# A change to a kernel

A Trainium2 kernel in Tile for eight cores. Each change is traced through the code before it is run; then its result is given, and at the end why.

## The inputs

From the reference program:

~~~python
D_MODEL = 1024
BATCH = 1
SEQ = 1024
DEPTH = 2
HEAD_DIM = 64
SWA_HEADS = 8
SWA_KV_HEADS = 2
SWA_WINDOW = 128
SWA_BLOCK = SWA_WINDOW
RWKV_HEADS = 8
RWKV_DIM = RWKV_HEADS * HEAD_DIM
RWKV_W_LORA = 64
RWKV_A_LORA = 64
RWKV_G_LORA = 128
RWKV_GN_EPS = 64e-5
NSA_HEADS = 16
NSA_KV_HEADS = 4
CMP_LEN = 32
CMP_STRIDE = 16
CMP_HIDDEN = 256
SEL_LEN = 64
N_SEL = 8
NSA_WINDOW = 256
NSA_QBLOCK = 64
N_BRANCH = 3
D_FF = 2816
CONV_WIDTH = 3
NORM_EPS = 1e-6
N_EVEN = (DEPTH + 1) // 2
N_ODD = DEPTH // 2
SWA_Q_COLS = SWA_HEADS * HEAD_DIM
SWA_KV_COLS = SWA_KV_HEADS * HEAD_DIM
SWA_COLS = SWA_Q_COLS + 2 * SWA_KV_COLS
RWKV_SPLITS = (RWKV_DIM, RWKV_DIM, RWKV_DIM, RWKV_W_LORA, RWKV_A_LORA, RWKV_G_LORA)
RWKV_COLS = sum(RWKV_SPLITS)
HY_COLS = SWA_COLS + RWKV_COLS
HY_OUT = SWA_Q_COLS + RWKV_DIM
NSA_KV_COLS = NSA_KV_HEADS * HEAD_DIM
NSA_SPLITS = (NSA_HEADS * HEAD_DIM,) + (NSA_KV_COLS,) * 6 + (NSA_HEADS * N_BRANCH,)
NSA_COLS = sum(NSA_SPLITS)
~~~

The reference program's inputs, by name, type and shape, before any split over the cores:

~~~text
x: bfloat16 [1, 1024, 1024]
mix_pre_g: bfloat16 [2, 1024]
mix_post_g: bfloat16 [2, 1024]
ffn_pre_g: bfloat16 [2, 1024]
ffn_post_g: bfloat16 [2, 1024]
hy_w_in: bfloat16 [1, 1024, 2560]
hy_w_out: bfloat16 [1, 1024, 1024]
swa_sinks: bfloat16 [1, 8]
rwkv_mu: bfloat16 [1, 1792]
rwkv_w0: bfloat16 [1, 512]
rwkv_w2: bfloat16 [1, 64, 512]
rwkv_a0: bfloat16 [1, 512]
rwkv_a2: bfloat16 [1, 64, 512]
rwkv_g2: bfloat16 [1, 128, 512]
rwkv_k_k: bfloat16 [1, 512]
rwkv_k_a: bfloat16 [1, 512]
rwkv_r_k: bfloat16 [1, 8, 64]
rwkv_ln_g: bfloat16 [1, 512]
rwkv_ln_b: bfloat16 [1, 512]
nsa_w_in: bfloat16 [1, 1024, 2608]
nsa_w_out: bfloat16 [1, 1024, 1024]
nsa_cmp_pos_k: bfloat16 [1, 32, 64]
nsa_cmp_w1_k: bfloat16 [1, 32, 64, 256]
nsa_cmp_w2_k: bfloat16 [1, 256, 64]
nsa_cmp_pos_v: bfloat16 [1, 32, 64]
nsa_cmp_w1_v: bfloat16 [1, 32, 64, 256]
nsa_cmp_w2_v: bfloat16 [1, 256, 64]
ffn_w_up: bfloat16 [2, 1024, 5632]
ffn_conv_w: bfloat16 [2, 3, 2816]
ffn_conv_b: bfloat16 [2, 2816]
ffn_w_down: bfloat16 [2, 2816, 1024]
~~~

## The kernel

This version passes the check below. Parts that the changes do not touch are left out, as marked.

~~~python
import contextlib
import numpy as np
import ml_dtypes
from concourse import mybir
import concourse.bass as bass
from concourse.kernels.custom_comms import mesh
from concourse.replica_groups import PhysicalAddress, get_dma_mask_from_physical, logical_to_physical_core_id
BF = mybir.dt.bfloat16
F32 = mybir.dt.float32
I32 = mybir.dt.int32
ACT = mybir.ActivationFunctionType
ALU = mybir.AluOpType
AX = mybir.AxisListType.X
GROUPS = [list(range(8))]
ds = bass.ds
NEG = -1e30
SELV = 3e38
def input_shard_spec():
    return {"x": (None, ("core_a", "core_b", "hbm"), None)}
def _bf(a):
    return np.asarray(a, np.float32).astype(ml_dtypes.bfloat16)
def _tables():
# ... lines 23 to 41 left out
    t["mlow"] = _bf(np.tile((same & (s > u)).astype(np.float32), (1, 4)))
# ... lines 43 to 77 left out
    for g in range(4):
        for r in range(4):
            sl = np.float32(2.0 ** (-8.0 * (4 * g + r + 1) / 16))
            s1 = np.float32(_bf(sl))
            s2 = np.float32(_bf(sl - s1))
            s3 = np.float32(_bf(sl - s1 - s2))
            for a, v in enumerate((s1, s2, s3)):
                qc[g, a + 1, :, r] = v
                qc[g, a + 4, :, r] = v
# ... lines 87 to 120 left out
def kernel(tc, ins, outs):
    nc = tc.nc
    V, S, G, PE, SY = nc.vector, nc.scalar, nc.gpsimd, nc.tensor, nc.sync
# ... lines 124 to 127 left out
    with tc.sbuf_pool(name="st", bufs=1) as st, tc.sbuf_pool(name="w1", bufs=1) as wp, \
# ... lines 129 to 131 left out
        def PM():
            return [pb.tile([128, 512], F32, tag="b", name="psm") for _ in range(2)]
        def PB(shape, dt=F32):
            phase["n"] += 1
            nb = phase["nb"]
            pool = phase["b"] if phase["n"] % (nb + 2) < nb else pb
            return pool.tile(shape, dt, tag="b", name="psb")
        def PD(shape, dt=F32):
            return phase["d"].tile(shape, dt, tag="d", name="psd")
        @contextlib.contextmanager
        def psum(nb, nd):
            with contextlib.ExitStack() as es:
                phase.update(n=0, nb=nb, b=es.enter_context(tc.psum_pool(name="pq", bufs=nb)) if nb else None,
                             d=es.enter_context(tc.psum_pool(name="pd", bufs=nd)) if nd else None)
                yield
        def load_const(n, dt, pre=None, parts=None):
            a = tabs[n]
            src = a[:, :] if pre is None else a[ds(pre, 1)].rearrange("o p f -> p (o f)")
            t = st.tile([src.shape[0], src.shape[1]], dt, name="c_" + n)
            SY.dma_start(out=t[:], in_=src)
            return t
        def mm(out, l, r, a=True, z=True):
            return PE.matmul(out, l, r, start=a, stop=z)
        x = st.tile([128, 1024], F32, name="xres")
        xb = tp.tile([128, 1024], BF, name="xb", tag="b2k", bufs=4)
        SY.dma_start(out=xb[:], in_=ins["x"][0])
        def row_bc(ap, n, name, pool=tp, tag=None):
            t = pool.tile([128, n], BF, name=name, tag=tag or name)
            SY.dma_start(out=t[:], in_=ap.to_broadcast([128, n]) if False else ap.partition_broadcast(128))
            return t
        def grow(nm, l):
            return row_bc(ins[nm][l], 1024, "grow", wp, tag="gpre" if "pre" in nm else "gpost")
        g_mix_pre = grow("mix_pre_g", 0)
        pz = wp.tile([128, 512], BF, name="pz", tag="gpost")
        V.memset(pz[:], 0.0)
        with tc.psum_pool(name="pwu", bufs=1) as pwu:
            pw0 = pwu.tile([128, 512], F32, name="pw0")
# ... lines 169 to 171 left out
        w_in = wp.tile([128, 8, 652], BF, tag="w_up", name="w_in")
        hw = ins["hy_w_in"][0].rearrange("(n p) c -> p n c", p=128)
        g4 = pid // 4
        def win(o, src, n=64):
            return SY.dma_start(out=w_in[:, :, o:o + n], in_=hw[:, :, ds(src, n)])
# ... lines 177 to 182 left out
        w2a = st.tile([128, 64], BF, name="w2a")
# ... lines 184 to 186 left out
        NCOL = 12
        cb16 = st.tile([128, NCOL], BF, name="cb16")
        G.memset(cb16[:], 0.0)
        cols = st.tile([128, NCOL], F32, name="cols")
        omu = st.tile([128, 4], F32, name="omu")
        half = st.tile([128, 2], F32, name="half")
        oka = st.tile([128, 1], F32, name="oka")
        nka = st.tile([128, 1], F32, name="nka")
        b2r = st.tile([128, 2], BF, name="b2r")
        geps = st.tile([128, 1], F32, name="geps")
# ... lines 197 to 199 left out
        def load_cols(dep):
            def put(out, src):
                order(S.dma_start(out=out, in_=src), dep)
            one_ = lambda a: a.rearrange("(p o) -> p o", o=1)
            mu = ins["rwkv_mu"][0]
            m2 = mu[0:1024].rearrange("(h c) -> h c", h=2)
            put(cb16[:, 2:4], mu[1536:1792].rearrange("(c p) -> p c", c=2))
            put(cb16[:, 0:1], m2[:, ds(pac * 64, 64)].unsqueeze(2))
            for c, n in ((4, "rwkv_w0"), (5, "rwkv_a0"), (6, "rwkv_k_k"), (7, "rwkv_k_a")):
                put(cb16[:, c:c + 1], ins[n][0][ds(pac * 64, 64)].unsqueeze(0).to_broadcast([2, 64]).unsqueeze(2))
            put(cb16[64:128, 1:2], one_(mu[ds(1024 + pac * 64, 64)]))
            put(cb16[:, 8:9], ins["rwkv_r_k"][0][ds(pac, 1)].to_broadcast([2, 64]).unsqueeze(2))
            put(cb16[:, 9:10], ins["swa_sinks"][0][ds(pac, 1)].partition_broadcast(128))
# ... lines 213 to 218 left out
        def sync_after(inst, dep):
            tc.add_manual_dep(inst.ins, dep.ins.name,
                              mybir.DependencyInfo(mybir.DependencyClass.Sync, mybir.DependencyReason.DATA),
                              reason="bulk load order")
        def load_wout(src, split, deps=None):
            t = wp.tile([128, 8, 1024], BF, tag="w_out", name="w_out")
            if split:
                for e in range(2):
                    SY.dma_start(out=t[64 * e:64 * e + 64, :, :],
                                 in_=src[512 * e:512 * e + 512, :].rearrange("(n p) c -> p n c", p=64))
            else:
                d = SY.dma_start(out=t[:], in_=src.rearrange("(n p) c -> p n c", p=128))
                if deps is not None:
                    deps.append(d)
            return t
        def load_dn(l, i, deps=None):
            dn = ins["ffn_w_down"][l].rearrange("(r q) c -> q r c", r=8)
            n = 128 if i < 2 else 96
            t = wp.tile([128, 8, 1024], BF, tag="w_out" if i == 2 else "w_dn%d" % i, name="w_dn%d" % i)
            d = SY.dma_start(out=t[0:n], in_=dn[128 * i:128 * i + n])
            if deps is not None:
                deps.append(d)
            return t
        def load_ffn(l, deps=None):
# ... lines 243 to 245 left out
            wu = wp.tile([128, 8, 704], BF, tag="w_up", name="w_up")
            SY.dma_start(out=wu[:, :, 0:352], in_=up[:, :, ds(pid * 352, 352)])
            SY.dma_start(out=wu[:, :, 352:704], in_=up[:, :, ds(2816 + pid * 352, 352)])
            cv16 = wp.tile([128, 3, 4], BF, tag="cv16", name="cv16")
            cv = wp.tile([128, 3, 4], F32, tag="cv", name="cv")
# ... lines 251 to 263 left out
        eps = st.tile([128, 1], F32, name="eps")
        V.memset(eps[:], 1e-6)
        one = st.tile([128, 1], F32, name="one")
        V.memset(one[:], 1.0)
        loaded = [S.preload_act_table_set("natural_log_exp_and_others")]
        def rsqrt(v, n):
            ti = tp.tile([128, 8], I32, name="rs_i")
            y = tp.tile([128, 3, 8], F32, name="rs_y")
            a = tp.tile([128, 2, 8], F32, name="rs_a")
# ... lines 273 to 281 left out
        def halves(ss, src, ns=(0, 1), after=None):
            for n in ns:
                junk = tp.tile([128, 512], BF, name="junk")
                i = S.activation(junk[:], src(n), ACT.Square, accum_out=ss[:, n:n + 1])
                if after is not None:
                    order(i, after)
        def H(t, n):
            return t[:, 512 * n:512 * n + 512]
        def order(inst, dep):
            tc.add_manual_dep(inst.ins, dep.ins.name,
                              mybir.DependencyInfo(mybir.DependencyClass.NoSync, mybir.DependencyReason.DATA),
                              reason="table order")
        def table(name, dep):
            d = S.preload_act_table_set(name)
            order(d, dep)
            loaded[0] = d
        def act(out, src, func, **kw):
            i = S.activation(out, src, func, **kw)
            if loaded[0] is not None:
                order(i, loaded[0])
            return i
        def inv_rms(src, bias, scale=1.0 / 1024):
            l = tp.tile([128, 1], F32, name="q_l")
            r = tp.tile([128, 1], F32, name="q_r")
            act(l[:], src, ACT.Ln, scale=scale, bias=bias)
            return r, act(r[:], l[:], ACT.Exp, scale=-0.5)
        def prep(g, src=None, after=None):
            src = x if src is None else src
            ss = tp.tile([128, 2], F32, name="ssA")
            halves(ss, lambda n: H(src, n), after=after)
            A = tp.tile([128, 1], F32, name="sA")
            V.tensor_tensor(out=A[:], in0=ss[:, 0:1], in1=ss[:, 1:2], op=ALU.add)
            xg = tp.tile([128, 1024], BF, name="xg", tag="xg", bufs=1)
            for n in range(2):
                (V if src is not x else G).tensor_tensor(out=H(xg, n), in0=H(src, n), in1=H(g, n), op=ALU.mult)
            return A, xg
        evac, vevac = [], []
        def spread(srcs, nwarm, pw=None):
            mine = tp.tile([128, 8, 128], BF, name="mine", bufs=1)
            with tc.psum_pool(name="pt", bufs=4) as ptp, contextlib.ExitStack() as es:
                for c in range(4):
                    pt = ptp.tile([128, 2, 128], F32, name="pt")
# ... lines 324 to 331 left out
                if pw is None:
                    pw = es.enter_context(tc.psum_pool(name="pw", bufs=1)).tile([128, 512], F32, name="pw")
                for _ in range(nwarm):
                    mm(pw[:, 0:256], ident[:], mine[:, 0:2, :])
            hT = [wp.tile([128, 8, 2, 128], BF, tag="hT%d" % c, name="hT%d" % c) for c in range(4)]
# ... lines 337 to 343 left out
        def diag(r, r2=None):
            dg = tp.tile([128, 128], BF, name="dg")
            if r2 is None:
                V.tensor_scalar(out=dg[:], in0=ident[:], scalar1=r[:], scalar2=None, op0=ALU.mult)
            else:
                lastdg[0] = V.tensor_scalar(out=dg[:], in0=ident[:], scalar1=r[:], scalar2=r2[:], op0=ALU.mult, op1=ALU.mult)
            return dg
        def gather_first(pre):
            A, xg = pre
            r, ri = inv_rms(A[:], eps[:])
            table("exp_and_others", ri)
            return spread([(xg, diag(r))], 26), ri, evac[-1]
        lastmm = [None]
        HALVES = ((0, 512), (512, 1024))
        PIECES = ((0, 512), (512, 768), (768, 1024))
        def out_proj(pm, lhs, w):
            for a, b in PIECES:
                for kk in range(8):
                    lastmm[0] = mm(pm[a // 512][:, a % 512:a % 512 + b - a], lhs(kk), w[:, kk, a:b], kk == 0, kk == 7)
        def cross(pm, g_post, pre, g_next, func, PIECES=PIECES, nwarm=12):
            mg = tp.tile([128, 1024], F32, name="mg", tag="f4k")
            np_ = len(PIECES)
            ss = tp.tile([128, np_], F32, name="ss")
            h = tp.tile([128, 2], F32, name="q_h")
            with contextlib.ExitStack() as es:
                if g_next is not None:
                    A, xg = pre
                    mgg = tp.tile([128, 1024], BF, name="mgg", tag="b2k", bufs=4)
                    sb = tp.tile([128, np_], F32, name="sb")
                    sc = tp.tile([128, np_], F32, name="sc")
                    Ab = tp.tile([128, 1], F32, name="q_A")
                    V.tensor_scalar(out=Ab[:], in0=A[:], scalar1=1.0 / 1024, scalar2=1e-6, op0=ALU.mult, op1=ALU.add)
                    pw = es.enter_context(tc.psum_pool(name="pw", bufs=1)).tile([128, 512], F32, name="pw")
# ... lines 377 to 379 left out
                for j, (a, b) in enumerate(PIECES):
                    src = pm[a // 512][:, a % 512:a % 512 + b - a]
                    junk = tp.tile([128, 512], BF, name="junk")
                    S.activation(junk[:, 0:b - a], src, ACT.Square, accum_out=ss[:, j:j + 1])
                    V.tensor_tensor(out=mg[:, a:b], in0=src, in1=g_post[:, a:b], op=ALU.mult)
                    if j == 0 and np_ == 2:
                        V.tensor_scalar(out=h[:, 1:2], in0=ss[:, 0:1], scalar1=1.0 / 1024, scalar2=1e-6,
                                        op0=ALU.mult, op1=ALU.add)
                    if j == 1 and np_ == 3:
                        V.tensor_tensor(out=h[:, 0:1], in0=ss[:, 0:1], in1=ss[:, 1:2], op=ALU.add)
                        V.tensor_scalar(out=h[:, 1:2], in0=h[:, 0:1], scalar1=1.0 / 1024, scalar2=1e-6,
# ... lines 391 to 395 left out
                    junk = tp.tile([128, 512], BF, name="junk")
                    S.activation(junk[:, 0:b - a], mg[:, a:b], ACT.Square, accum_out=sc[:, j:j + 1])
                    jk = tp.tile([128, 512], BF, name="junkv")
# ... lines 399 to 403 left out
                t = tp.tile([128, 6], F32, name="q_t")
# ... lines 405 to 415 left out
                d2 = tp.tile([128, 128], BF, name="dg")
# ... lines 417 to 425 left out
        def fl(t):
            return t[:].rearrange("p a b -> p (a b)")
        def proj(ps, w, c0, m, hT, part=None):
            for c in (range(4) if part is None else (part,)):
                for hf in range(2):
                    for k in range(2):
                        mm(ps[0:m, hf, :], w[:, 2 * c + k, c0:c0 + m], hT[c][:, 4 * hf:4 * hf + 4, k, :],
                           c + k == 0, c == 3 and k == 1)
        def proj2(w, hT, c0, c1, m=128):
            ps = [PD([128, 2, 512]), PD([128, 2, 512])]
            for part in range(4):
                for p_, c in zip(ps, (c0, c1)):
                    proj(p_, w, c, m, hT, part)
            return ps
        def layer0(hT):
            stage = contextlib.ExitStack()
            with tc.sbuf_pool(name="l0", bufs=1) as L, tc.sbuf_pool(name="l0t", bufs=2) as lt, stage:
                stage.enter_context(psum(0, 3))
                TAGS = dict(thw="u1", Apa="u1", tha="u2", Apb="u2", ld="u3", ATa="u3", Lc="u4", ATb="u4",
                            lo="u5", Xa="u5", vT="u6", Xb="u6")
                def T(shape, name, dt=BF):
                    return L.tile(shape, dt, name=name, tag=TAGS.get(name, name))
                def project(c0):
                    p_ = PD([128, 2, 512])
                    proj(p_, w_in, c0, 128, hT)
                    return p_
                def shifted(p_, ci, name):
                    ta = tp.tile([128, 1024], F32, name="ta", tag="f4k")
                    tb = tp.tile([128, 1024], F32, name="tb", tag="f4k")
                    S.activation(ta[:], fl(p_), ACT.Copy, scale=omu[:, ci:ci + 1])
                    S.activation(tb[:], fl(p_), ACT.Copy, scale=cols[:, ci:ci + 1])
                    o = T([128, 1024], name)
                    G.tensor_tensor(out=o[:, 1:1024], in0=ta[:, 1:1024], in1=tb[:, 0:1023], op=ALU.add)
                    G.tensor_copy(o[:, 0:1], ta[:, 0:1])
                    return o
                ps, ps_lo = proj2(w_in, hT, 0, 384)
                t1 = tp.tile([128, 1024], F32, name="t1", tag="f4k")
# ... lines 463 to 467 left out
                t1 = tp.tile([128, 1024], F32, name="t1", tag="f4k")
# ... lines 469 to 518 left out
                EP = T([128, 8, 65], "EP")
                G.memset(EP[:, :, 0:1], 1.0)
                S.activation(EP[:, :, 1:65], v8(Lc), ACT.Exp)
                EN = T([128, 512], "EN")
                S.activation(EN[:], Lc[:], ACT.Exp, scale=-1.0)
                EC = T([128, 8], "EC", F32)
# ... lines 525 to 528 left out
                AR = T([128, 4, 2, 128], "AR")
# ... lines 530 to 568 left out
                X = [T([128, 8, 128], "Xa"), T([128, 8, 128], "Xb")]
# ... lines 570 to 572 left out
                def chunk(h, lhs, j, dst, m, eng):
                    hr = slice(64 * h, 64 * h + 64)
                    p_ = PB([128, 4, 128])
                    for q in range(4):
                        mm(p_[:, q, :], lhs[hr, 128 * q:128 * q + 128], AR[hr, q, j, :])
                    o = dst[:, 4 * h:4 * h + 4, :]
                    if eng is V:
                        V.tensor_tensor(out=o, in0=p_[:], in1=m, op=ALU.mult)
                    else:
                        S.activation(o, p_[:], ACT.Copy)
                        G.tensor_tensor(out=o, in0=o, in1=m, op=ALU.mult)
# ... lines 584 to 616 left out
                def side_gate():
                    gl = gl_sh
                    ti_ = S.activation(gl[:], gl[:], ACT.Tanh, scale=0.5)
                    table("natural_log_exp_and_others", ti_)
                    G.tensor_scalar(out=gl[:], in0=gl[:], scalar1=0.5, scalar2=0.5, op0=ALU.mult, op1=ALU.add)
                    sg["g"] = gl
                gt = T([128, 8, 64], "gt")
                bon = T([128, 2, 4], "bon", F32)
                def side_bonus():
                    pg = PB([128, 8, 64])
                    for i in range(8):
                        mm(pg[:, i, :], sg["g"][:, 128 * i:128 * i + 128], g2[:])
                    S.activation(gt[:], pg[:], ACT.Copy)
                    rkk = T([128, 512], "rkk")
                    G.tensor_tensor(out=rkk[:], in0=kp[:], in1=r[:], op=ALU.mult)
                    pbo = PB([128, 4, 2])
                    for q in range(4):
                        mm(pbo[:, q, :], rkk[:, 128 * q:128 * q + 128], b2r[:])
                    V.tensor_copy(bon[:].rearrange("p h q -> p q h"), pbo[:])
# ... lines 636 to 638 left out
                def side_diag():
                    G.tensor_tensor(out=dE[:], in0=ident[0:64, 0:64].unsqueeze(1).to_broadcast([64, 16, 64]),
                                    in1=ECj[:].rearrange("p a b -> p (a b)").unsqueeze(2).to_broadcast([64, 16, 64]),
                                    op=ALU.mult)
                def side_affine():
                    lb = lambda t: t[:].unsqueeze(1).to_broadcast([128, 8, 64])
                    G.tensor_tensor(out=G1[:], in0=gt[:], in1=lb(lng), op=ALU.mult)
                    G.tensor_tensor(out=G2[:], in0=Vt[:, :, 64:128],
                                    in1=bon[:].rearrange("p a b -> p (a b)").unsqueeze(2).to_broadcast([128, 8, 64]),
                                    op=ALU.mult)
                    G.tensor_tensor(out=G2[:], in0=G2[:], in1=lb(lnb), op=ALU.add)
                    G.tensor_tensor(out=G2[:], in0=G2[:], in1=gt[:], op=ALU.mult)
                def side_incl(lhs, dst):
                    for h in range(2):
                        chunk(h, lhs, 1, dst, mask(m1, 1), S)
# ... lines 654 to 683 left out
                X = X[xi]
# ... lines 685 to 688 left out
                RT = T([64, 8, 128], "RT")
                O = T([128, 8, 128], "O")
# ... lines 691 to 693 left out
                def trans(dst, er, e, flip, eng=V):
                    p_ = PB([64, 8, 64])
                    for ti in range(8):
                        l, r_ = X[er, ti, 0:64], Btok[er, ti, :]
                        mm(p_[:, ti, :], *((r_, l) if flip else (l, r_)))
                    V.tensor_tensor(out=dst[:], in0=p_[:], in1=dE[:, e:16:2, :], op=ALU.add)
                def inflow(dst, er):
                    p_ = PB([64, 8, 64])
                    for ti in range(8):
                        mm(p_[:, ti, :], Btok[er, ti, :], X[er, ti, 64:128], True, False)
                        mm(p_[:, ti, :], Ktok[er, ti, :], Vc[er, ti, :], False, True)
                    S.activation(dst[:], p_[:], ACT.Copy)
                def pair():
                    pc = PB([64, 8, 64])
                    for ti in range(7):
                        mm(pc[:, ti, :], P1[:, ti, :], P2T[:, ti, :])
                    V.tensor_copy(Pc[:, 0:7], pc[:, 0:7])
                    pn = PB([64, 8, 64])
                    for ti in range(7):
                        mm(pn[:, ti, :], i64, N2[:, ti, :], True, False)
                        mm(pn[:, ti, :], P2T[:, ti, :], N1[:, ti, :], False, True)
                    S.activation(Nc[:, 0:7], pn[:, 0:7], ACT.Copy)
                    G.tensor_copy(Se[:, 1, :], Nc[:, 0, :])
                def step(j):
                    pc = PB([64, 64])
                    mm(pc[:], i64, Nc[:, j, :], True, False)
                    mm(pc[:], Pc[:, j, :], Se[:, j, :], False, True)
                    V.tensor_copy(Se[:, j + 1, :], pc[:])
                def odd(h):
                    po = PB([64, 4, 64])
                    for q in range(4):
                        ti = 4 * h + q
                        mm(po[:, q, :], i64, N1[:, ti, :], True, False)
                        mm(po[:, q, :], P1T[:, ti, :], Se[:, ti, :], False, True)
                    S.activation(So[:, 4 * h:4 * h + 4], po[:], ACT.Copy)
                def fill_rt(h):
                    pr = PB([64, 4, 128])
                    for q in range(4):
                        ti = 4 * h + q
                        mm(pr[:, q, :], X[:, ti, 0:64], AMr[:, ti, :], True, False)
                        mm(pr[:, q, :], ident[:, 64 * h:64 * h + 64], AR[:, q, 1, :], False, True)
                    S.activation(RT[:, 4 * h:4 * h + 4, :], pr[:], ACT.Copy)
# ... lines 736 to 740 left out
                def fill_s(a):
                    sw["s%d" % a] = pS = PD([128, 4, 256])
                    for b in range(4):
                        i = 4 * a + b
                        mm(pS[:, b, :], qT[:, 128 * i:128 * i + 128], kT[:, 128 * i:128 * i + 256], True, False)
                        bo = 256 if i == 0 else 0
                        mm(pS[:, b, :], ident[:], swab[:, bo:bo + 256], False, True)
                def fill_m(p):
                    pS = sw["s%d" % (p // 2)]
                    i, b = 2 * p, 2 * (p % 2)
                    n2 = negm[:, i:i + 2]
                    V.reduce_max(n2, pS[:, b:b + 2, :], axis=AX)
                    V.tensor_scalar(out=n2, in0=n2, scalar1=sink, scalar2=-1.0, op0=ALU.max, op1=ALU.mult)
                    for j in range(2):
                        act(Pm[:, i + j, :], pS[:, b + j, :], ACT.Exp, bias=negm[:, i + j:i + j + 1],
                            accum_out=sm[:, i + j:i + j + 1])
                def fill_sum():
                    es = T([128, 8], "es", F32)
                    act(es[:], negm[:], ACT.Exp, bias=sink)
                    V.tensor_tensor(out=sm[:], in0=sm[:], in1=es[:], op=ALU.add)
                    V.reciprocal(rec[:], sm[:])
                def fill_pt(a):
                    pT = PD([128, 8, 128], BF)
                    for b in range(4):
                        for e in range(2):
                            PE.transpose(pT[:, 2 * b + e, :], Pm[:, 4 * a + b, 128 * e:128 * e + 128], ident[:])
                    PT = lt.tile([128, 8, 128], BF, name="swaPT")
                    S.activation(PT[:], pT[:], ACT.Copy)
                    sw[a] = PT
                def fill_o(a):
                    pO = PD([128, 4, 64])
                    for b in range(4):
                        i = 4 * a + b
                        if i > 0:
                            mm(pO[:, b, :], sw[a][:, 2 * b, :], Vt[:, i - 1, 0:64], True, False)
                        mm(pO[:, b, :], sw[a][:, 2 * b + 1, :], Vt[:, i, 0:64], i == 0, True)
                    V.tensor_tensor(out=O[:, 4 * a:4 * a + 4, 0:64], in0=pO[:],
                                    in1=rec[:, 4 * a:4 * a + 4].unsqueeze(2).to_broadcast([128, 4, 64]), op=ALU.mult)
                def out_half(h):
# ... lines 780 to 787 left out
                    ysq = lt.tile([128, 4, 64], F32, name="ysq")
                    S.activation(ysq[:], py[:], ACT.Square)
                    var = lt.tile([128, 4], F32, name="var")
# ... lines 791 to 793 left out
                    yc = lt.tile([128, 4, 64], F32, name="yc")
# ... lines 795 to 797 left out
                os_ = tp.tile([128, 8, 128], BF, name="os_", tag="b2k", bufs=4)
                def send_half(h):
                    pt = PB([128, 4, 128], BF)
                    for i in range(4):
                        PE.transpose(pt[:, i, :], O[:, 4 * h + i, :], ident[:])
                    if h == 0:
                        S.activation(os_[:, 0:4], pt[:], ACT.Copy)
                    else:
                        V.tensor_copy(os_[:, 4:8], pt[:])
# ... lines 807 to 840 left out
                orc = tp.tile([128, 8, 128], BF, name="orc", tag="b2k", bufs=4)
# ... lines 842 to 845 left out
        def ffn_layer(f, hT):
            wu, cv, wd = f["wu"], f["cv"], f["wd"]
            recs = []
            for i in range(3):
# ... lines 850 to 855 left out
                c1 = tp.tile([128, 1024], F32, name="c1", tag="f4k")
# ... lines 857 to 863 left out
                ge = tp.tile([128, 1024], BF, name="ge", tag="b2k", bufs=4)
# ... lines 865 to 868 left out
                ac = tp.tile([128, 8, 128], BF, name="ac", tag="b2k", bufs=4)
                V.tensor_tensor(out=ac[0:m].rearrange("p a b -> p (a b)"), in0=fl(pv)[0:m], in1=ge[0:m], op=ALU.mult)
                rc = tp.tile([128, 8, 128], BF, name="rc", tag="rc%d" % i, bufs=1)
# ... lines 872 to 875 left out
            def dn(i, kk, a, b):
                m = 128 if i < 2 else 96
                return mm(pm[a // 512][:, a % 512:a % 512 + b - a], recs[i][0:m, kk, :], wd[i][0:m, kk, a:b],
                          i == 0 and kk == 0, i == 2 and kk == 7)
            for i in range(2):
                for kk in range(8):
                    for n in range(2):
                        last = dn(i, kk, 512 * n, 512 * n + 512)
                    if i == 1 and kk == 4:
                        mid = last
            for a, b in HALVES:
# ... lines 887 to 897 left out
        g2 = st.tile([128, 64], BF, name="g2")
# ... lines 899 to 916 left out
        nw = wp.tile([128, 8, 652], BF, tag="w_up", name="w_in")
# ... lines 918 to 924 left out
        with tc.sbuf_pool(name="l1", bufs=1) as L, tc.sbuf_pool(name="l1t", bufs=2) as np1:
            def T(shape, name, dt=BF):
                return L.tile(shape, dt, name=name)
            def LC(n, dt, pre=None, rows=None, dst=None):
                a = tabs[n]
                src = a[:, :] if pre is None else a[ds(pre, 1)].rearrange("o p f -> p (o f)")
                if dst is None:
                    t = T([src.shape[0], src.shape[1]], "c_" + n, dt)
                    dst = t[:]
                else:
                    t = None
                late(SY.dma_start(out=dst, in_=src))
                return t
            def late(d):
                sync_after(d, early)
            parS = pid % 2
            Q = T([128, 4, 4, 128], "Q")
            ksT = T([128, 1024], "ksT")
            kwT = T([128, 1280], "kwT")
            kcT = T([128, 64], "kcT")
            LC("qcon", BF, gq, dst=Q[64:128].rearrange("p a b c -> p (a b c)"))
            LC("kcon", BF, dst=ksT[64:128, :])
            LC("kwcon", BF, dst=kwT[64:128, :])
            LC("kccon", BF, dst=kcT[64:128, :])
            tri = LC("tri", BF, parS)
            triT = LC("triT", BF, parS)
            cm = LC("cm", BF, parS)
            fo = LC("fo", F32, parS)
            cbk = LC("cb", F32, parS)
            wm = LC("wm", BF)
            wmT = LC("wmT", BF)
            V.memset(kwT[0:64, 0:256], 0.0)
            V.memset(kcT[0:64, :], 0.0)
            zer = T([1, 320], "zer")
            V.memset(zer[:], 0.0)
            w1s, w2s, poss = [], [], []
            for nm in ("k", "v"):
                w1 = T([128, 16, 256], "cw1" + nm)
                late(SY.dma_start(out=w1[:], in_=ins["nsa_cmp_w1_" + nm][0].rearrange("(m l) d f -> (l d) m f", l=2)))
                w2 = T([128, 2, 64], "cw2" + nm)
                late(SY.dma_start(out=w2[:], in_=ins["nsa_cmp_w2_" + nm][0].rearrange("(a p) d -> p a d", p=128)))
                po = T([128, 16], "cpo" + nm)
                pa = ins["nsa_cmp_pos_" + nm][0].rearrange("(m l) d -> l d m", l=2)
                for l in range(2):
                    late(SY.dma_start(out=po[64 * l:64 * l + 64, :], in_=pa[l]))
                w1s.append(w1)
                w2s.append(w2)
                poss.append(po)
            pbias = T([128, 4], "pbias", F32)
            with tc.psum_pool(name="pbi", bufs=1) as pbi:
                pp_ = pbi.tile([128, 4], F32, name="pp")
                for a in range(2):
                    for fh in range(2):
                        for m in range(16):
                            last = mm(pp_[:, 2 * a + fh:2 * a + fh + 1], w1s[a][:, m, 128 * fh:128 * fh + 128],
                                      poss[a][:, m:m + 1], m == 0, m == 15)
                            order(last, lastmm[0])
                lastmm[0] = last
                hT = cross(pm, g_post, pre, g_next, "gelu_apprx_tanh_and_others", HALVES, 6)
                order(V.tensor_copy(pbias[:], pp_[:]), vevac[-1])
            hTd = [t[:].rearrange("p (i w) k t -> p w i k t", w=2) for t in hT]
            with psum(2, 2):
                ps, ps2 = proj2(nw, hT, 256, 384)
                kc2 = [T([128, 1024], "kc2"), T([128, 1024], "vc2")]
                for a in range(2):
                    sr = fl(ps)[64 * a:64 * a + 64, :]
                    first = V.tensor_copy(kc2[a][0:64, :], sr)
                    S.activation(kc2[a][64:128, 0:1023], sr[:, 1:1024], ACT.Copy)
                g_mix_post = grow("mix_post_g", 1)
                with_dep = []
                g_next = grow("ffn_pre_g", 1)
                pre = prep(g_next)
                w_out = load_wout(ins["nsa_w_out"][0], False, with_dep)
                ffn = load_ffn(1, with_dep)
                for d in with_dep:
                    sync_after(d, first)
                V.tensor_copy(ksT[0:64, :], fl(ps2)[0:64, :])
                S.activation(kwT[0:64, 256:1280], fl(ps2)[64:128, :], ACT.Copy)
                for m in range(2):
                    pq = PB([128, 512])
                    for k in range(8):
                        mm(pq[:], nw[:, k, 128 * m:128 * m + 128], hTd[k // 2][:, ds(par, 1), :, k % 2, :], k == 0, k == 7)
                    for e in range(2):
                        dst = Q[0:64, :, 2 * m + e, :]
                        src = pq[64 * e:64 * e + 64, :].rearrange("p (i t) -> p i t", i=4)
                        if e == 0:
                            V.tensor_scalar(out=dst, in0=src, scalar1=0.125, scalar2=None, op0=ALU.mult)
                        else:
                            S.activation(dst, src, ACT.Copy, scale=0.125)
                wide = lambda t: t.rearrange("p (a b) -> p a b", b=128)[:, 0:3:2, :]
                def win_steps():
                    for i in range(4):
                        mx = np1.tile([128, 4], F32, name="wmx")
                        for r in range(4):
                            pS = PB([128, 384])
                            mm(pS[:], Q[:, i, r, :], kwT[:, ds(par * 128 + 256 * i, 384)], True, False)
                            mm(wide(pS[:]), ident[:], wide(wm[:]), False, True)
                            V.reduce_max(mx[:, r:r + 1], pS[:], axis=AX)
                            yield
                        nw_ = np1.tile([128, 4], BF, name="nwm")
                        V.tensor_scalar(out=nw_[:], in0=mx[:], scalar1=-1.0, scalar2=None, op0=ALU.mult)
                        ps_ = PB([1, 4, 128])
                        for r in range(4):
                            mm(ps_[:, r, :], nw_[:, r:r + 1], ident[:])
                        S.activation(Q[64:65, i], ps_[:], ACT.Copy)
                wins = win_steps()
                vcm = T([64, 64], "vcm")
                for a in range(2):
                    hd = T([128, 2, 63], "hd%d" % a)
                    ph = PB([128, 2, 63])
                    for fh in range(2):
                        for m in range(16):
                            if m % 8 == 0:
                                next(wins, None)
                            mm(ph[:, fh, :], w1s[a][:, m, 128 * fh:128 * fh + 128], kc2[a][:, 2 * m:2 * m + 993:16],
                               m == 0, m == 15)
                    for fh in range(2):
                        hdi = act(hd[:, fh, :], ph[:, fh, :], ACT.Gelu_apprx_tanh, bias=pbias[:, 2 * a + fh:2 * a + fh + 1])
                    po = PB([64, 64])
                    for fh in range(2):
                        if a == 0:
                            mm(po[:, 0:63], w2s[0][:, fh, :], hd[:, fh, :], fh == 0, fh == 1)
                        else:
                            mm(po[0:63, :], hd[:, fh, :], w2s[1][:, fh, :], fh == 0, fh == 1)
                    if a == 0:
                        V.tensor_copy(kcT[0:64, 0:63], po[:, 0:63])
                    else:
                        V.tensor_copy(vcm[0:63, :], po[0:63, :])
                pg = PB([128, 4, 12])
                for i in range(4):
                    next(wins, None)
                    for k in range(8):
                        mm(pg[:, i, :], hTd[k // 2][:, ds(par, 1), i, k % 2, :], nw[:, k, 640:652], k == 0, k == 7)
                gate = T([128, 4, 12], "gate", F32)
                gti = act(gate[:], pg[:], ACT.Tanh, scale=0.5)
                order(gti, hdi)
                table("natural_log_exp_and_others", gti)
                V.tensor_scalar(out=gate[:], in0=gate[:], scalar1=0.5, scalar2=0.5, op0=ALU.mult, op1=ALU.add)
                ps = PD([128, 2, 512])
                for c in range(4):
                    next(wins, None)
                    proj(ps, nw, 512, 128, hT, c)
                for _ in wins:
                    pass
                vv = T([128, 1024], "vv")
                V.tensor_copy(vv[:, 0:512], ps[:, 0, :])
                S.activation(vv[:, 512:1024], ps[:, 1, :], ACT.Copy)
                VS = T([128, 8, 65], "VS")
                VW = T([128, 10, 65], "VW")
                G.memset(VW[:, 0:2, :], 0.0)
                G.memset(VW[:, :, 64:65], 1.0)
                G.memset(VS[:, :, 64:65], 1.0)
                pv = PB([128, 8, 128], BF)
                for i in range(8):
                    PE.transpose(pv[:, i, :], vv[:, 128 * i:128 * i + 128], ident[:])
                V.tensor_copy(VS[:, :, 0:64], pv[:, :, 0:64])
                S.activation(VW[:, 2:10, 0:64], pv[:, :, 64:128], ACT.Copy)
            osd = T([128, 8, 2, 128], "osd")
            with tc.psum_pool(name="ps", bufs=3) as psp, tc.psum_pool(name="pm", bufs=2) as pmp, \
                    tc.psum_pool(name="pi", bufs=1) as pip:
                bc = lambda a, n=64: a.unsqueeze(len(a.shape)).to_broadcast([*a.shape, n])
                gt4 = gate[:].rearrange("p i (r b) -> p b i r", b=3)
                oacc = T([128, 16, 64], "oacc", F32)
                owin = T([128, 16, 64], "owin", F32)
                NM = [T([128, 4, 17], "NM%d" % i) for i in range(4)]
                for i in range(4):
                    V.memset(NM[i][:], 0.0)
                cs = {}
                def M(shape, dt=F32):
                    return pmp.tile(shape, dt, tag="m", name="psm2")
                def I(shape, dt=F32):
                    return pip.tile(shape, dt, tag="i", name="psi")
                def cmp_scores(b):
                    pc = M([128, 2, 4, 64])
                    for j in range(2):
                        i = 2 * b + j
                        mm(pc[:, j], ident[:], cm[:, 64 * i:64 * i + 64].unsqueeze(1).to_broadcast([128, 4, 64]), True, False)
                        for r in range(4):
                            mm(pc[:, j, r, :], Q[:, i, r, :], kcT[:, :], False, r == 3)
                    nm = np1.tile([128, 8], F32, name="cnm")
                    pcv = pc[:].rearrange("p j r c -> p (j r) c")
                    V.reduce_max(nm[:], pcv, axis=AX)
                    V.tensor_scalar(out=nm[:], in0=nm[:], scalar1=-1e20, scalar2=None, op0=ALU.max)
                    e4 = np1.tile([128, 8, 64], F32, name="e4")
                    V.tensor_tensor(out=e4[:], in0=pcv, in1=bc(nm[:]), op=ALU.subtract)
                    act(e4[:], e4[:], ACT.Exp)
                    sm = np1.tile([128, 8], F32, name="csm")
                    V.reduce_sum(sm[:], e4[:], axis=AX)
                    V.tensor_scalar(out=sm[:], in0=sm[:], scalar1=0.5, scalar2=None, op0=ALU.max)
                    V.reciprocal(sm[:], sm[:])
                    pnb = np1.tile([128, 8, 64], BF, name="pnb")
                    G.tensor_tensor(out=pnb[:], in0=e4[:], in1=bc(sm[:]), op=ALU.mult)
                    cs[b] = (e4, sm, pnb)
                def cmp_select():
                    e4, sm, _ = cs[1]
                    e5 = np1.tile([128, 2, 4, 64], F32, name="e5", bufs=1)
                    V.tensor_tensor(out=e5[:].rearrange("p j r c -> p (j r) c"), in0=e4[:], in1=bc(sm[:]), op=ALU.mult)
                    pgs = np1.tile([128, 2, 65], F32, name="pgs", bufs=1)
                    V.memset(pgs[:, :, 0:1], 0.0)
                    V.reduce_sum(pgs[:, :, 1:65], e5[:].rearrange("p j r c -> p j c r"), axis=AX)
                    imp = np1.tile([128, 2, 16], F32, name="imp", bufs=1)
                    imb = np1.tile([128, 2, 16], F32, name="imb", bufs=1)
                    V.reduce_sum(imp[:], pgs[:, :, 1:65].rearrange("p j (a b) -> p j a b", b=4), axis=AX)
                    V.reduce_sum(imb[:], pgs[:, :, 0:64].rearrange("p j (a b) -> p j a b", b=4), axis=AX)
                    V.tensor_tensor(out=imp[:], in0=imp[:], in1=imb[:], op=ALU.add)
                    f2 = lambda t: t[:, 32:64].rearrange("p (j a) -> p j a", j=2)
                    V.tensor_tensor(out=imp[:], in0=imp[:], in1=f2(fo), op=ALU.add)
                    m8 = np1.tile([128, 2, 8], F32, name="m8", bufs=1)
                    for j in range(2):
                        V.max(out=m8[:, j, :], in_=imp[:, j, :])
                    for j in range(2):
                        V.match_replace(out=imb[:, j, :], in_to_replace=m8[:, j, :], in_values=imp[:, j, :], imm_value=SELV)
                    V.tensor_scalar(out=imb[:], in0=imb[:], scalar1=1e38, scalar2=NEG, op0=ALU.is_lt, op1=ALU.mult)
                    for j in range(2):
                        V.tensor_tensor(out=NM[2 + j][:, :, 1:17], in0=imb[:, j].unsqueeze(1).to_broadcast([128, 4, 16]),
                                        in1=cbk[:, 32 + 16 * j:48 + 16 * j].unsqueeze(1).to_broadcast([128, 4, 16]), op=ALU.min)
                        put_sel(2 + j)
                def put_sel(i):
                    ps_ = I([17, 4, 128])
                    for r in range(4):
                        mm(ps_[:, r, :], NM[i][:, r, :], ident[:])
                    S.activation(Q[96:113, i], ps_[:], ACT.Copy)
                def cmp_out(b):
                    _, _, pnb = cs[b]
                    pct = I([64, 8, 128], BF)
                    for r in range(8):
                        PE.transpose(pct[:, r, :], pnb[:, r, :], ident[:])
                    pcs = np1.tile([64, 8, 128], BF, name="pcs")
                    S.activation(pcs[:], pct[:], ACT.Copy)
                    poc = M([128, 8, 64])
                    for r in range(8):
                        mm(poc[:, r, :], pcs[0:63, r, :], vcm[0:63, :])
                    V.tensor_tensor(out=oacc[:, 8 * b:8 * b + 8].rearrange("p (i r) c -> p i r c", i=2),
                                    in0=poc[:].rearrange("p (i r) c -> p i r c", i=2),
                                    in1=bc(gt4[:, 0, 2 * b:2 * b + 2, :]), op=ALU.mult)
                def sel_max(i):
                    nk = 256 * (i + 1)
                    nc_ = (nk + 511) // 512
                    mx = np1.tile([128, 4, 2], F32, name="smx")
                    for r in range(4):
                        for c in range(nc_):
                            n0 = 512 * c
                            w = min(512, nk - n0)
                            last = c == nc_ - 1
                            pS = M([128, 512])
                            mm(pS[:, 0:w], Q[:, i, r, :], ksT[:, n0:n0 + w], True, not last)
                            if last:
                                mm(pS[:, w - 256:w], ident[:], tri[:], False, True)
                            V.reduce_max(mx[:, r, c:c + 1], pS[:, 0:w], axis=AX)
                            yield
                    if nc_ == 2:
                        V.tensor_tensor(out=mx[:, :, 0], in0=mx[:, :, 0], in1=mx[:, :, 1], op=ALU.max)
                    V.tensor_scalar(out=NM[i][:, :, 0], in0=mx[:, :, 0], scalar1=-1.0, scalar2=None, op0=ALU.mult)
                    put_sel(i)
                def soft_pv(i, kind):
                    nb = 3 if kind == 2 else 2 * (i + 1)
                    st_ = {}
                    def scores(b):
                        if b == 0 and kind == 1:
                            oa = oacc[:, 4 * i:4 * i + 4]
                            G.tensor_tensor(out=oa, in0=oa, in1=owin[:, 4 * i:4 * i + 4], op=ALU.add)
                        pS = psp.tile([128, 4, 128], F32, tag="s", name="pss")
                        if kind == 2:
                            lhs = kwT[:, ds(par * 128 + (256 * i + 128 * b), 128)]
                            mk = {0: 0, 2: 1}.get(b)
                            mt = wmT
                        else:
                            lhs = ksT[:, 128 * b:128 * b + 128]
                            mk = b - 2 * i if b >= 2 * i else None
                            mt = triT
                        mm(pS[:], lhs, Q[:, i, :, :], True, mk is None)
                        if mk is not None:
                            mm(pS[:], ident[:], mt[:, 128 * mk:128 * mk + 128].unsqueeze(1).to_broadcast([128, 4, 128]),
                               False, True)
                        P = np1.tile([128, 4, 128], BF, name="Pexp", bufs=4)
                        act(P[:], pS[:], ACT.Exp)
                        return P
                    def product(b, P):
                        if b == 0:
                            st_["po"] = po = pb.tile([128, 4, 65], F32, tag="b", name="po")
                            mm(po[:].rearrange("p a b -> p (a b)"), zer[:, 0:128], zer[:, 0:260], True, False)
                        po = st_["po"]
                        for r in range(4):
                            rhs = VW[:, ds(par + (2 * i + b), 1), :] if kind == 2 else VS[:, b, :]
                            mm(po[:, r, :], P[:, r, :], rhs, False, b == nb - 1 and r == 3)
                        if b < nb - 1:
                            return
                        sc = np1.tile([128, 4], F32, name="sc%d" % kind)
                        V.reciprocal(sc[:], po[:, :, 64])
                        V.tensor_tensor(out=sc[:], in0=sc[:], in1=gt4[:, kind, i, :], op=ALU.mult)
                        oa = oacc[:, 4 * i:4 * i + 4]
                        if kind == 2:
                            V.tensor_tensor(out=owin[:, 4 * i:4 * i + 4], in0=po[:, :, 0:64], in1=bc(sc[:]), op=ALU.mult)
                            return
                        ot = np1.tile([128, 4, 64], F32, name="ot%d" % kind)
                        V.tensor_tensor(out=ot[:], in0=po[:, :, 0:64], in1=bc(sc[:]), op=ALU.mult)
                        ob = np1.tile([128, 256], BF, name="ob")
                        V.tensor_tensor(out=ob[:].rearrange("p (a b) -> p a b", b=64), in0=oa, in1=ot[:], op=ALU.add)
                        pot = I([128, 2, 128], BF)
                        for m in range(2):
                            PE.transpose(pot[:, m, :], ob[:, 128 * m:128 * m + 128], ident[:])
                        V.tensor_copy(osd[:, 2 * i:2 * i + 2], pot[:].unsqueeze(1).to_broadcast([128, 2, 2, 128]))
                    return [(scores, product, b) for b in range(nb)]
                pend = []
                def run(jobs, depth=2):
                    for sc_, pr, b in jobs:
                        pend.append((pr, b, sc_(b)))
                        if len(pend) > depth:
                            pr_, b_, P_ = pend.pop(0)
                            pr_(b_, P_)
                def weave(steps, jobs):
                    steps, n = list(steps), len(jobs)
                    done = 0
                    for j in range(n):
                        run(jobs[j:j + 1])
                        while done < (len(steps) * (j + 1) + n - 1) // n:
                            fn, arg = steps[done]
                            if arg is None:
                                fn()
                            else:
                                next(fn, None)
                            done += 1
                def maxima(i):
                    g_ = sel_max(i)
                    return [(g_, 0)] * (4 * ((256 * (i + 1) + 511) // 512) + 1)
                one_ = lambda f, *a: [(lambda: f(*a), None)]
                cmp_scores(1)
                weave(maxima(0) + one_(cmp_select), soft_pv(0, 2) + soft_pv(1, 2))
                weave(one_(cmp_scores, 0) + one_(cmp_out, 1) + maxima(1) + one_(cmp_out, 0), soft_pv(2, 2) + soft_pv(3, 2))
                weave(maxima(3), soft_pv(0, 1) + soft_pv(1, 1))
                weave(maxima(2), soft_pv(3, 1))
                run(soft_pv(2, 1))
                while pend:
                    pr_, b_, P_ = pend.pop(0)
                    pr_(b_, P_)
                warm = psp.tile([128, 512], F32, tag="s", name="warm")
                for _ in range(8):
                    mm(warm[:], ident[:], osd[:, 4:6])
            orv = T([128, 8, 2, 128], "orv")
            mesh.tile_mesh_alltoall_device(tc, orv[:].rearrange("p s a b -> p s (a b)"),
                                           osd[:].rearrange("p s a b -> p s (a b)"), replica_groups=GROUPS)
            pm = PM()
            orw = orv[:].rearrange("p (g w) a b -> p w g a b", w=2)
            out_proj(pm, lambda kk: orw[:, ds(par, 1), kk // 2, kk % 2, :], w_out)
            hT = cross(pm, g_mix_post, pre, g_next, "gelu_apprx_tanh_and_others")
        g_post = grow("ffn_post_g", 1)
        fin = tail.enter_context(tc.sbuf_pool(name="fin", bufs=1))
        xa = [fin.tile([128, 4, 512], BF, name="xa%d" % n) for n in range(4)]
        for t in xa:
            G.memset(t[:], 0.0)
        with psum(0, 3):
            pm, last, early = ffn_layer(ffn, hT)
        for d in ffn["late"]:
            sync_after(d, early)
        mg, r1 = cross(pm, g_post, None, None, None, HALVES)
        xo = [tp.tile([128, 512], BF, name="xo%d" % n, bufs=1) for n in range(2)]
        for n in range(2):
            V.scalar_tensor_tensor(out=xo[n][:], in0=H(mg, n), scalar=r1[:], in1=H(x, n), op0=ALU.mult, op1=ALU.add)
        with tc.collective(replica_groups=GROUPS, shared_outs=[t[:] for t in xa], sems=4) as cc:
            for arm in tc.SwitchCoreId([mybir.EngineType.Pool]):
                rank = arm.logical % 8
                phys = [logical_to_physical_core_id(arm.logical - rank + r, arm.node_id_4) for r in range(8)]
                root = PhysicalAddress.from_phys(phys[0], node_id=arm.node_id_4)
                masks = [get_dma_mask_from_physical(p, phys[0]) for p in phys]
                g = rank // 4
                for n in range(2):
                    cc.remote_dma(xa[2 * g + n][:, rank % 4, :], xo[n][:], remote_sem=cc.sems[2 * g + n], pid=root.pnc,
                                  routing_id=root.rid, dma_engine_mask=masks[rank])
                if rank == 0:
                    for k in range(4):
                        cc.wait_inc(cc.sems[k], sum(bin(m).count("1") for m in masks[4 * (k // 2):4 * (k // 2) + 4]),
                                    acquire=[xa[k][:]])
        o = outs[0][0].rearrange("(r p) d -> p r d", p=128)
        for k in (0, 2, 1, 3):
            SY.dma_start(out=o[:, 4 * (k // 2):4 * (k // 2) + 4, 512 * (k % 2):512 * (k % 2) + 512], in_=xa[k][:])
~~~

## The check

Each version is built for the chip and then run in the instruction-level simulator with its race detector on. The run must end, and the outputs must be finite and agree with the reference within bounds. A version can fail by a data race, a semaphore race, a deadlock, NaN or inf, wrong values, a read of memory that it has not written, or a refusal by the build. The simulator fills memory that was never written with NaN and refuses most reads of bytes that still belong to an earlier tile. Tile gives a tile its slot at its first write; tiles of one tag take their slots in the order in which the code first writes them, while other ready work may be reordered; a deadlock over slots is found when the kernel is built.

## Change 1, to the kernel above

~~~diff
--- before.py
+++ after.py
@@ -1138,7 +1138,6 @@
                     for j in range(2):
                         V.tensor_tensor(out=NM[2 + j][:, :, 1:17], in0=imb[:, j].unsqueeze(1).to_broadcast([128, 4, 16]),
                                         in1=cbk[:, 32 + 16 * j:48 + 16 * j].unsqueeze(1).to_broadcast([128, 4, 16]), op=ALU.min)
-                        put_sel(2 + j)
                 def put_sel(i):
                     ps_ = I([17, 4, 128])
                     for r in range(4):
@@ -1180,9 +1179,6 @@
                     nb = 3 if kind == 2 else 2 * (i + 1)
                     st_ = {}
                     def scores(b):
-                        if b == 0 and kind == 1:
-                            oa = oacc[:, 4 * i:4 * i + 4]
-                            G.tensor_tensor(out=oa, in0=oa, in1=owin[:, 4 * i:4 * i + 4], op=ALU.add)
                         pS = psp.tile([128, 4, 128], F32, tag="s", name="pss")
                         if kind == 2:
                             lhs = kwT[:, ds(par * 128 + (256 * i + 128 * b), 128)]
@@ -1200,6 +1196,9 @@
                         act(P[:], pS[:], ACT.Exp)
                         return P
                     def product(b, P):
+                        if b == 0 and kind == 1:
+                            oa = oacc[:, 4 * i:4 * i + 4]
+                            G.tensor_tensor(out=oa, in0=oa, in1=owin[:, 4 * i:4 * i + 4], op=ALU.add)
                         if b == 0:
                             st_["po"] = po = pb.tile([128, 4, 65], F32, tag="b", name="po")
                             mm(po[:].rearrange("p a b -> p (a b)"), zer[:, 0:128], zer[:, 0:260], True, False)
@@ -1249,10 +1248,14 @@
                     return [(g_, 0)] * (4 * ((256 * (i + 1) + 511) // 512) + 1)
                 one_ = lambda f, *a: [(lambda: f(*a), None)]
                 cmp_scores(1)
-                weave(maxima(0) + one_(cmp_select), soft_pv(0, 2) + soft_pv(1, 2))
-                weave(one_(cmp_scores, 0) + one_(cmp_out, 1) + maxima(1) + one_(cmp_out, 0), soft_pv(2, 2) + soft_pv(3, 2))
-                weave(maxima(3), soft_pv(0, 1) + soft_pv(1, 1))
-                weave(maxima(2), soft_pv(3, 1))
+                weave(maxima(0), soft_pv(0, 2))
+                cmp_select()
+                weave(one_(cmp_scores, 0), soft_pv(1, 2))
+                s3 = soft_pv(3, 1)
+                weave(one_(put_sel, 2) + one_(put_sel, 3) + maxima(3) + one_(cmp_out, 1), soft_pv(2, 2) + soft_pv(3, 2))
+                weave(maxima(1) + one_(cmp_out, 0), s3[:4])
+                weave(maxima(2), s3[4:] + soft_pv(0, 1))
+                run(soft_pv(1, 1))
                 run(soft_pv(2, 1))
                 while pend:
                     pr_, b_, P_ = pend.pop(0)
~~~

### Trace

1. The diff, hunk by hunk.
 - Hunk 1 drops `put_sel(2 + j)` from `cmp_select`. It touches the PSUM tag `i` (one slot), `NM[2]`, `NM[3]` and `Q[96:113, 2:4]`.
 - Hunk 2 drops the GpSimd add `oacc += owin` from `scores` (b == 0, kind 1).
 - Hunk 3 puts the same add at the head of `product` (b == 0, kind 1).
 - Hunk 4 rewrites the driver. `cmp_select()` runs between two weaves, `put_sel` for 2 and 3 become steps, `s3 = soft_pv(3, 1)` is split `[:4]` / `[4:]`, and `cmp_out` and the maxima move. It touches the order of use of tags `s`, `m`, `i`, `b`, `Pexp`, `smx`, `e4`, `csm` and `pnb`. No shape changes.

2. Does every step still run? `weave` runs steps while `done < (len(steps) * (j + 1) + n - 1) // n`, so at j = n-1 the bound equals len(steps).
 - Weave 1: 5 steps, 3 jobs, bounds 2, 4, 5.
 - Weave 2: 1 step, 3 jobs, bound 1 at j = 0.
 - Weave 3: 1+1+9+1 = 12 steps, 6 jobs, bounds 2, 4, ..., 12.
 - Weave 4: 5+1 = 6 steps, 4 jobs, bounds 2, 3, 5, 6.
 - Weave 5: 9 steps, 4+2 = 6 jobs, bounds 2, 3, 5, 6, 8, 9.
 
 `maxima(3)` has 4*2 yields plus one final `next`, which runs the tail with `put_sel(i)`. Each generator therefore finishes in its weave. The jobs cover kind 2 for i = 0..3 and kind 1 for i = 3, 0, 1, 2, each once.

3. Does removing `put_sel` from `cmp_select` leave `sel_max(2)` or `sel_max(3)` with an unmasked Q? `sel_max` reads `Q[:, i, r, :]` over all 128 rows. In weave 3, job 0 issues the scores of (2,2) b=0, then steps 1 and 2: `put_sel(2)` and `put_sel(3)`. Step 3 is the first `maxima(3)` read. `maxima(2)` starts in weave 5. `NM[2 + j][:, :, 1:17]` was written by `cmp_select()` before weave 2, and column 0 is still 0 from `V.memset(NM[i][:], 0.0)`. The contents of Q match those of the earlier version at both reads.

4. Does a window or compressed score now read Q in another state?
 - (2,2) b=0 reads Q[:, 2] before `put_sel(2)`; b=1 and b=2 read it after. Rows 96:113 then hold either qcon values or NM values, including -1e30.
 - The partner rows of kwT come from `kwcon`, filled in `_tables`, which is partly left out.
 - The printed code still bears on it. Before the change, windows 0 and 1 were scored with qcon rows and windows 2 and 3 with NM rows under the same kwT, with per-row maxima taken in `win_steps` from qcon rows. A nonzero kwT row would have put -1e30 into windows 2 and 3 wherever a block is unselected.
 - So those rows contribute nothing, on the evidence of a passing result. The table itself is unseen.
 - (3,2) b=2 is scored in job 5, before step 11 writes the final `put_sel(3)`, so no window meets the final maximum either. (0,2) b=2 likewise precedes step 5 of weave 1.
 - `cmp_scores(1)` comes before everything. `cmp_scores(0)` follows the whole of `maxima(0)` and precedes `maxima(1)`, as it did.

5. Is each kind 1 score after its final `put_sel`?
 - i=3: `maxima(3)` ends in weave 3; s3 starts in weave 4.
 - i=0: ended in weave 1; used in weave 5.
 - i=1: ends at step 5 of weave 4; used in the `run` after weave 5.
 - i=2: ends at step 9 of weave 5; used last.
 
 Tile orders a read after a write that was traced earlier, so each pair is covered.

6. The moved add: are oacc and owin both written by then? `run` keeps two jobs pending.
 - At the start of weave 4, pend holds (3,2) b=1 and b=2.
 - Job s3[0] pops (3,2) b=1.
 - Job s3[1] pops (3,2) b=2; its tail is `V.tensor_tensor(out=owin[:, 4 * i:4 * i + 4]...` for 12:16.
 - Job s3[2] pops s3 b=0, and the add for 12:16 is traced there.
 
 At s3[0]'s score, owin[12:16] was not yet written, so only the new place is sound with this driver. oacc[8:16] was written by `cmp_out(1)`, step 12 of weave 3.
 - For (0,1): `cmp_out(0)` is step 6 of weave 4 and writes oacc[0:8]; the product of (0,1) b=0 is popped after weave 5, in the first job of `run(soft_pv(1, 1))`. owin[0:4] was written in weave 2.
 - For (1,1) and (2,1): owin[4:8] and owin[8:12] were finished in weave 3.

7. Is any oacc block overwritten after its add? `cmp_out(0)` writes 0:8, while s3's add touches 12:16. `cmp_out(1)` precedes all adds. Each add is guarded by b == 0 and happens once. The final `in0=oa` in `product` is traced later, at b = nb-1, in the same function, where `oa` is assigned again before use. For nb = 2 the order is b=0 (add), then b=1 (read). These are SBUF fp32 operands on GpSimd; the engine touches no PSUM here.

8. The split of s3: `st_` lives in the closure of the single `soft_pv(3, 1)` call, so `st_["po"]` set at b=0 serves b=1..7. Pops are FIFO, so products of different i never interleave: one `po` is open at a time. The opening `zer` matmul has start True over all 260 columns of its own bank; the Trainium skill's PSUM page says such a start clears bits over the whole bank, and no other group is open there.

9. Slots, in program order.
 - Pexp: two pending plus one new is 3, of 4.
 - Tag `s`: each tile of `scores` is read at once by `act`.
 - Tag `m` (2): `sel_max` reduces its pS before yielding, and `poc` is consumed inside `cmp_out`.
 - Tag `i` (1): `put_sel`, `pct` and `pot` each write and then copy out before the next first write.
 - `e4`, `csm`, `pnb`: two tiles each for two slots, with cs[1] still alive at `cmp_out(1)` and no third request.
 - `smx`: one live at a time, since generators never overlap.
 
 Could `pot` wait on something that needs its slot? It needs `ob`, hence oacc from `cmp_out`, whose `pct` is first written earlier in code. No cycle forms.

10. `cmp_select()` before `cmp_scores(0)`: it uses `cs[1]`, set by `cmp_scores(1)`. `one_(put_sel, 2)` binds f and a through the call, so there is no late binding. The Exp table set is unchanged throughout. The tail is also unchanged: the last writer of `osd[:, 4:6]`, read by `warm`, is still (2,1).

11. Weighing: the riskiest new access is the s3 add over oacc[12:16] and owin[12:16]. It is closed by `if len(pend) > depth:`, which pops (3,2) b=2 before s3 b=0, and by `cmp_out(1)` at the end of weave 3. What remains is the unseen `kwcon` rows, which the earlier mixture of Q states makes harmless. The forecast is that the version will pass.

Verdict before the run: it passes the check (chance of passing: 95 in 100).

### Result

The version passed the check.

## Why change 1 passed

A near version read memory that it had not written, or went out of bounds:

~~~text
concourse.bass_interp.WorkerFailure: Worker process crashed during simulation: 1 (exit code 1), 2 (exit code 1), 3 (exit code 1), 4 (exit code 1), 5 (exit code 1), 6 (exit code 1), 7 (exit code 1), 8 (exit code 1)
Worker 1 raised RuntimeError: Attempt to read data for sbuf tensor owin_2241 (id: 268) accessed memory that's potentially conflicting with
- G2_615 (line 447, id: 113)
(The other workers' errors are in this exception's `raised`, and on stderr.)
~~~

From that version to this one:

~~~diff
--- before.py
+++ after.py
@@ -1180,7 +1180,4 @@
                     st_ = {}
                     def scores(b):
-                        if b == 0 and kind == 1:
-                            oa = oacc[:, 4 * i:4 * i + 4]
-                            G.tensor_tensor(out=oa, in0=oa, in1=owin[:, 4 * i:4 * i + 4], op=ALU.add)
                         pS = psp.tile([128, 4, 128], F32, tag="s", name="pss")
                         if kind == 2:
@@ -1200,4 +1197,7 @@
                         return P
                     def product(b, P):
+                        if b == 0 and kind == 1:
+                            oa = oacc[:, 4 * i:4 * i + 4]
+                            G.tensor_tensor(out=oa, in0=oa, in1=owin[:, 4 * i:4 * i + 4], op=ALU.add)
                         if b == 0:
                             st_["po"] = po = pb.tile([128, 4, 65], F32, tag="b", name="po")
~~~

The weakest place is the sum that reads `in1=owin[:, 4 * i:4 * i + 4]` for i = 3. Its block, `owin[12:16]`, is written only at the end of the last product of window 3.

`run` calls `sc_(b)` first and pops only under `if len(pend) > depth:`. When `s3[0]` is scored, the products of (3, 2) b=1 and b=2 are still pending. They are popped by `s3[0]` and `s3[1]`, and the product of (3, 1) b=0 by `s3[2]`. With the add under `if b == 0 and kind == 1:` in `product`, the read is traced after the write, and Tile orders it.

The near version kept the same lines in `scores`. There the add for i = 3 is traced two pops before its block is written. Its message says the data read for `owin_2241` is "potentially conflicting with" `G2_615`, a layer 0 tile: the bytes still belonged to that tile. The add is the only reader of `owin`. The message names no slice; 12:16 is likely, since the other three blocks are written earlier.

In the original kernel the add also stood in `scores`, but `weave(maxima(3), soft_pv(0, 1) + soft_pv(1, 1))` came between window 3 and `soft_pv(3, 1)`, draining the pending products. The deciding rule is from the code (score first, pop two jobs later) and the message.

On a chip. No chip run of this version is shown, and a pass in the simulator leaves that open.

The trace in hindsight. Step 6 decided it: it walked `pend` across weave 4, found `owin[12:16]` written at the pop by `s3[1]` and read at the pop by `s3[2]`, and noted that a read at `s3[0]`'s score would come too early. That is the near version's failure.

Step 4 leaned on `kwcon`, filled in `_tables`, which is partly left out; its inference from the mixed Q states is supported by this run's values. The run also settles the slot doubts of step 9 for this build.

To carry over. When jobs of a software pipeline are reordered, list what is still pending at each new job's score, and check that any block read in the score part was written by a product already popped.
